# A change to a kernel

A Trainium2 kernel in Tile. Each change is traced through the code before it is run; then its result is given, and at the end why.

## The inputs

From the reference program:

~~~python
D_MODEL = 1024
BATCH = 1
SEQ = 256
DEPTH = 2
CTX_LEN = 256
GRID_W = 64
N_MIXERS = 4
N_MOD = 9
D_FF = 2816
EPS = 1e-6
NEG = -1e30
NA_HEADS = 16
NA_HD = D_MODEL // NA_HEADS
NA_WIN_R = 8
NA_WIN_C = 16
NA_QBLK_C = 16
NA_KBLK_C = NA_QBLK_C + NA_WIN_C
ML_HEADS = 4
ML_HD = D_MODEL // ML_HEADS
ML_CONV = 3
ML_CHUNK = 64
DA_HEADS = 8
DA_HD = D_MODEL // DA_HEADS // 2
DA_QBLK = 128
ROPE_BASE = 10000.0
GLA_HEADS = 4
GLA_DK = D_MODEL // 2 // GLA_HEADS
GLA_DV = D_MODEL // GLA_HEADS
GLA_RANK = 16
GLA_TAU = 16.0
GLA_CHUNK = 64
LAYERS_PER_MIXER = tuple((DEPTH - m + N_MIXERS - 1) // N_MIXERS for m in range(N_MIXERS))
kernel_name = 'hybrid_interleaved_diffusion_block'
_drawn_inputs = setup_inputs
def setup_inputs(seed: int = 0) -> dict:
    key = jax.random.key(seed)
    ks = jax.random.split(key, 32)
    D = D_MODEL
    n_na, n_ml, n_da, n_gla = LAYERS_PER_MIXER
    dk_t = GLA_HEADS * GLA_DK
    def nrm(i, shape, std):
        return std * jax.random.normal(ks[i], shape, jnp.float32)
    def gain(i, shape):
        return 1.0 + nrm(i, shape, 0.02)
    ig_b = nrm(14, (n_ml, 2, 1, ML_HEADS), 0.1)
    fg_b = jax.random.uniform(ks[15], (n_ml, 2, 1, ML_HEADS), jnp.float32, 3.0, 6.0)
    ml_gate_b = jnp.concatenate([ig_b, fg_b], axis=2).reshape(n_ml, 4 * ML_HEADS)
    return {
        'x': nrm(0, (BATCH, SEQ, D), 1.0),
        'c': nrm(1, (BATCH, D), 1.0),
        'ctx': nrm(2, (BATCH, CTX_LEN, D), 1.0),
        'c_ctx': nrm(3, (D,), 1.0),
        'ada_w': nrm(4, (DEPTH, D, N_MOD * D), 0.5 * D ** -0.5),
        'ada_b': nrm(5, (DEPTH, N_MOD * D), 0.01),
        'norm_g': gain(6, (DEPTH, 3, D)),
        'ffn_w13': nrm(7, (DEPTH, 2, D, 2 * D_FF), D ** -0.5),
        'ffn_w2': nrm(8, (DEPTH, 2, D_FF, D), D_FF ** -0.5),
        'final_g': gain(9, (D,)),
        'na_w_kvq': nrm(10, (n_na, D, 3 * D), D ** -0.5),
        'na_rpb': nrm(11, (n_na, NA_HEADS, 2 * NA_WIN_R - 1, 2 * NA_WIN_C - 1), 0.02),
        'na_w_o': nrm(12, (n_na, D, D), D ** -0.5),
        'ml_w_in': nrm(13, (n_ml, D, 4 * D + 4 * ML_HEADS), D ** -0.5),
        'ml_gate_b': ml_gate_b,
        'ml_conv_w': nrm(16, (n_ml, ML_CONV, 2 * D), ML_CONV ** -0.5),
        'ml_norm_g': gain(17, (n_ml, D)),
        'ml_w_o': nrm(18, (n_ml, D, D), D ** -0.5),
        'da_w_kvq': nrm(19, (n_da, D, 3 * D), D ** -0.5),
        'da_lam': nrm(20, (n_da, 4, DA_HD), 0.1),
        'da_norm_g': gain(21, (n_da, D)),
        'da_w_o': nrm(22, (n_da, D, D), D ** -0.5),
        'gla_w_in': nrm(23, (n_gla, D, 2 * dk_t + 2 * D + 2 * GLA_RANK), D ** -0.5),
        'gla_w_gate_up': nrm(24, (n_gla, 2, GLA_RANK, dk_t), GLA_RANK ** -0.5),
        'gla_b_gate': nrm(25, (n_gla, 2, dk_t), 0.1),
        'gla_norm_g': gain(26, (n_gla, D)),
        'gla_w_o': nrm(27, (n_gla, D, D), D ** -0.5),
    }
def setup_inputs(seed=0):
    import zlib
    import numpy as np
    out = dict(_drawn_inputs(seed))
    spreads = {}
    factors = {'ada_b': 4.582,
     'norm_g': 8.0,
     'final_g': 8.099,
     'na_rpb': 64.0,
     'ml_norm_g': 64.0,
     'ml_conv_w': 7.944}
    for name, (base, spread) in spreads.items():
        noise = np.random.default_rng([zlib.crc32(name.encode()), seed]).standard_normal(out[name].shape)
        drawn = base * np.exp(spread * noise) if base else spread * noise
        out[name] = __import__('jax').numpy.asarray(drawn.astype(out[name].dtype))
    for name, factor in factors.items():
        out[name] = (out[name] * factor).astype(out[name].dtype)
    return out
~~~

## The kernel

This version passes the check below. Parts that the changes do not touch are left out, as marked.

~~~python
from contextlib import ExitStack
import numpy as np
import concourse.bass as bass
import concourse.tile as tile
from concourse import mybir
from concourse.masks import make_identity
from concourse._compat import with_exitstack
F32 = mybir.dt.float32
F32R = mybir.dt.float32r
AF = mybir.ActivationFunctionType
ALU = mybir.AluOpType
AX = mybir.AxisListType
P = 128
D = 1024
KD = D // P
NL = 256
NT = 512
DFF = 2816
KF = DFF // P
GROUPS = ((0, 6), (6, 8), (14, 8))
EPS = 1e-6
NEG = -1e30
LAT, CTX = 0, 1
BOTH = (LAT, CTX)
NSPLIT = 4
ML_ORDER = "q0 q1 q2 o0 q3 o1 g k0 v0 k1 v1 k2 v2 k3 v3 o2 o3".split()
ML_NORM = "q1"
HALF = (slice(0, NL), slice(NL, NT))
@with_exitstack
def hybrid_block(ctx: ExitStack, tc: tile.TileContext, h_in, s_in, s_row, ada0, ada, ada_b, norm_g, final_g,
# ... lines 31 to 33 left out
    V, S, G, T = nc.vector, nc.scalar, nc.gpsimd, nc.tensor
    const = ctx.enter_context(tc.tile_pool(name="const", bufs=1))
    big = ctx.enter_context(tc.tile_pool(name="big", bufs=1))
    wp = ctx.enter_context(tc.tile_pool(name="wp", bufs=5))
    tmp = ctx.enter_context(tc.tile_pool(name="tmp", bufs=2))
    ps = ctx.enter_context(tc.tile_pool(name="ps", bufs=1, space=bass.MemoryType.PSUM))
    def acc(shape, name):
        return ps.tile(shape, F32, tag="acc", name=name, bufs=4)
    def ps_s(shape, name):
        return ps.tile(shape, F32, tag="s", name=name, bufs=2)
    def ps_t(shape, name):
        return ps.tile(shape, F32, tag="t", name=name, bufs=2)
    h = big.tile([P, KD, NT], F32, name="h")
    a_h = big.tile([P, KD, NT + 8], F32R, name="a_h")
    a_l = big.tile([P, KD, NT + 8], F32R, name="a_l")
    g_h = big.tile([P, KD, NT], F32R, name="g_h")
    g_l = big.tile([P, KD, NT], F32R, name="g_l")
    A = (a_h, a_l)
    GG = (g_h, g_l)
    sv = const.tile([P, KD, 32], F32, name="sv")
# ... lines 54 to 56 left out
    ab = const.tile([P, 2, 9, KD, 2], F32, name="ab")
    nc.scalar.dma_start(out=ab, in_=ada_b)
    ng = const.tile([P, 2, 3, KD, 2], F32, name="ng")
    nc.scalar.dma_start(out=ng, in_=norm_g)
    fg = const.tile([P, KD], F32, name="fg")
    nc.scalar.dma_start(out=fg, in_=final_g)
    S.activation(out=sv, in_=sv, func=AF.Silu)
    ident = const.tile([P, P], F32, name="ident")
    make_identity(nc, ident)
    ones = const.tile([P, P], F32, name="ones")
    V.memset(ones, 1.0)
    mhalf = const.tile([P, 2], F32, name="mhalf")
    V.memset(mhalf, -0.5)
    mod = [const.tile([P, 9, KD, 2], F32, name=f"mod{i}") for i in range(2)]
    gain = [const.tile([P, 3, KD, 2], F32, name=f"gain{i}") for i in range(2)]
    def quad_load(pool, q):
        us = []
        for kh in range(2):
            u = pool.tile([P, 4, 512], F32, tag="adaw", name=f"adaq{q}_{kh}", bufs=4)
            nc.sync.dma_start(out=u, in_=ada0[q, kh])
            us.append(u)
        return us
    def quad_sum(gt, kh, u):
        for kc in range(4):
            for j in range(4):
                MM(gt[32 * j:32 * j + 32, 0, :], sv[:, 4 * kh + kc, :], u[:, kc, j * P:(j + 1) * P],
                   start=(kh == 0 and kc == 0), stop=(kh == 1 and kc == 3))
    def quad_end(pool, gt, q):
        gs = pool.tile([P, P], F32, tag="gs", name=f"gs{q}", bufs=2)
        V.tensor_copy(out=gs, in_=gt[:, 0, :])
        T.transpose(out=gt[:, 1, :], in_=gs, identity=ident)
        k = slice(2 * q, 2 * q + 2)
        src = gt[:, 1, :].rearrange("p (k m c) -> p k m c", k=2, m=2)[:, :, :, 0:2]
        V.tensor_tensor(out=mod[0][:, 0:2, k, :].rearrange("p m k r -> p k m r"), in0=src,
                        in1=ab[:, 0, 0:2, k, :].rearrange("p m k r -> p k m r"), op=ALU.add)
        V.scalar_tensor_tensor(out=gain[0][:, 0, k, :], in0=mod[0][:, 1, k, :], scalar=1.0, in1=ng[:, 0, 0, k, :],
                               op0=ALU.add, op1=ALU.mult)
    def ada_items(pool, items, bufs):
        sb = pool.tile([P, 2, D], F32, name=f"sb_{items[0][0]}_{items[0][1]}", bufs=1)
        def first():
            nc.sync.dma_start(out=sb, in_=bass.AP(tensor=s_row.tensor, offset=s_row.offset, ap=[[0, P], [1, 2 * D]]))
            S.activation(out=sb, in_=sb, func=AF.Silu)
        def item(li, m, kp, nr):
            u = pool.tile([P, 2, D], F32, tag="adaw", name=f"ada{li}_{m}_{kp}", bufs=bufs)
            nc.sync.dma_start(out=u, in_=ada[li, m, kp])
            for j in range(2):
                for r in range(nr):
                    junk = pool.tile([P, D], F32, tag="junk", name=f"jk{li}_{m}_{kp}_{j}_{r}", bufs=1)
# ... lines 105 to 116 left out
    class Units:
        def __init__(self):
            self.todo, self.ready, self.at, self.raw = [], {}, 0, None
        def plan(self, key, src, n=1024, inner=P):
            self.todo.append((key, src, n, inner))
        def fetch(self):
            if self.raw is None and self.at < len(self.todo):
                key, src, n, c = self.todo[self.at]
                self.raw = wp.tile([P, 2, 1024], F32, tag="raw", name=f"raw_{key}", bufs=2)
                nc.sync.dma_start(out=self.raw[:, 0:src.shape[1], :n], in_=src)
        def load(self):
# ... lines 128 to 134 left out
            for i in range(parts):
                wh = wp.tile([P, 1024], F32R, tag="wh", name=f"wh_{key}_{i}")
                wl = wp.tile([P, 1024], F32R, tag="wl", name=f"wl_{key}_{i}")
# ... lines 138 to 142 left out
            return pins
        def get(self, key, ahead=True):
            while key not in self.ready:
                self.load()
            r = self.ready.pop(key)
            if ahead:
                self.load()
            else:
                self.fetch()
            return r
    units = Units()
    def MM(*args, **kw):
        ins = T.matmul(*args, **kw)
        if in_order:
            tc.keep_in_program_order(ins)
    in_order = []
    def mm3(o, w, x, ks, cols, first=True, last=True):
        ks = list(ks)
        n = 3 * len(ks)
        i = 0
        for k in ks:
            for wi, xi in ((0, 0), (0, 1), (1, 0)):
                MM(o, w[wi][:, k, :], x[xi][:, k, cols], start=(first and i == 0), stop=(last and i == n - 1))
                i += 1
    def spread(main, side):
        done = 0
        for i, f in enumerate(main):
            f()
            while done * len(main) < (i + 1) * len(side):
                side[done]()
                done += 1
    ssq = {}
    def stat(hf, m, tag, apart):
        hm = h[:, m, HALF[hf]]
        if m == 0:
            ssq[hf] = [tmp.tile([P, NL], F32, tag=f"ssq{hf}", name=f"ssq{hf}_{tag}", bufs=1)]
            S.activation(out=ssq[hf][0], in_=hm, func=AF.Square)
            return
        sq = tmp.tile([P, NL], F32, tag="sq", name=f"sq{hf}_{tag}_{m}", bufs=2)
        S.activation(out=sq, in_=hm, func=AF.Square)
        if m == KD - 1 and apart:
            ssq[hf].append(sq)
        else:
            V.tensor_tensor(out=ssq[hf][0], in0=ssq[hf][0], in1=sq, op=ALU.add)
    def rstd_diag(sqs, nfeat, tag):
# ... lines 188 to 191 left out
        ms = tmp.tile([P, 2], F32, tag="ms", name=f"ms_{tag}")
        V.tensor_scalar(out=ms, in0=st, scalar1=1.0 / nfeat, scalar2=EPS, op0=ALU.mult, op1=ALU.add)
        rs = tmp.tile([P, 2], F32, tag="rs", name=f"rs_{tag}")
        G.tensor_tensor(out=rs, in0=ms, in1=mhalf, op=ALU.pow)
        dg = tmp.tile([P, 2, P], F32, tag="dg", name=f"dg_{tag}", bufs=2)
# ... lines 197 to 199 left out
    def rstd_rows(dg, tag):
        bc = ps_s([P, NL], f"bc_{tag}")
        MM(bc, ones, dg.rearrange("p i c -> p (i c)"), start=True, stop=True)
        return bc
    def norm_k(li, n, hf, bc, k):
        tag = f"n{li}_{n}_{hf}_{k}"
        sh = mod[li][:, 3 * n, k, hf:hf + 1]
        u = tmp.tile([P, NL], F32, tag="u", name=f"u_{tag}", bufs=3)
        V.scalar_tensor_tensor(out=u, in0=h[:, k, HALF[hf]], scalar=gain[li][:, n, k, hf:hf + 1], in1=bc,
                               op0=ALU.mult, op1=ALU.mult)
        ah = a_h[:, k, HALF[hf]]
        S.activation(out=ah, in_=u, func=AF.Identity, bias=sh)
        V.scalar_tensor_tensor(out=a_l[:, k, HALF[hf]], in0=u, scalar=sh, in1=ah.bitcast(F32),
                               op0=ALU.add, op1=ALU.subtract)
    def norm_begin(li, n, hf):
        dg = rstd_diag(ssq[hf], D, f"n{li}_{n}_{hf}")
        def rest(ks=range(KD), bc=None):
            if bc is None:
                bc = rstd_rows(dg, f"n{li}_{n}_{hf}")
            for k in ks:
                norm_k(li, n, hf, bc, k)
            return bc
        return rest
    deferred = []
    def run_deferred():
        while deferred:
            deferred.pop(0)()
    anchor = [None]
    def residual(po, li, gm, m, hf, tag, do_stat):
        cols = HALF[hf]
        anchor[0] = V.scalar_tensor_tensor(out=h[:, m, cols], in0=po, scalar=mod[li][:, gm, m, hf:hf + 1],
                                           in1=h[:, m, cols], op0=ALU.mult, op1=ALU.add)
        if do_stat:
            stat(hf, m, tag, hf == CTX or do_stat == "end")
    def scaled(li, n, m):
        gn = gain[li][:, n, m, 0:1]
        hm, xh = h[:, m, HALF[LAT]], a_h[:, m, HALF[CTX]]
        S.activation(out=xh, in_=hm, func=AF.Copy, scale=gn)
        V.scalar_tensor_tensor(out=a_l[:, m, HALF[CTX]], in0=hm, scalar=gn, in1=xh.bitcast(F32), op0=ALU.mult,
                               op1=ALU.subtract)
    def out_proj(li, gm, nk, x, key, halves, nxt=None, begun=(), slot=None, raw=False):
        do_stat = nxt is not None
        nsplit = NSPLIT if do_stat and len(halves) == 2 else 0
        late = []
        full = slice(0, NT) if len(halves) == 2 else HALF[LAT]
        nf = full.stop
        for m in range(KD):
            if m < len(begun):
                po, w, k0 = begun[m]
            else:
                if m % 2 == 0:
                    ws = units.get(f"{key}_{m // 2}", not raw or m < KD - 2)
# ... lines 252 to 255 left out
                w, k0 = ws[m % 2], 0
                po = None
            if m < KD - nsplit:
                if m == 0 and not begun:
                    begun2 = []
                    for w_ in ws:
                        po = acc([P, nf], f"po_{key}_{len(begun2)}")
                        mm3(po, w_, x, range(nk - 1), full, last=False)
                        begun2.append(po)
                if m < 2 and not begun:
                    po, k0 = begun2[m], nk - 1
                if po is None:
                    po = acc([P, nf], f"po_{key}_{m}")
                mm3(po, w, x, range(k0, nk), full, first=(k0 == 0))
                for hf in halves:
                    residual(po[:, HALF[hf]], li, gm, m, hf, key, do_stat)
                if raw:
                    scaled(*nxt, m)
            else:
                po = acc([P, NL], f"pol_{key}_{m}")
                mm3(po, w, x, range(nk), HALF[LAT])
                residual(po, li, gm, m, LAT, key, do_stat)
                late.append((m, w))
        if not do_stat:
# ... lines 280 to 284 left out
        for i, (m, w) in enumerate(late):
            po = acc([P, NL], f"poc_{key}_{m}")
            mm3(po, w, x, range(nk), HALF[CTX])
            residual(po, li, gm, m, CTX, key, do_stat)
            if i == 0:
                rest = norm_begin(*nxt, LAT)
# ... lines 291 to 295 left out
    def ffn_units(f, halves):
        for gi, (j0, nj) in enumerate(GROUPS):
            for j in range(j0, j0 + nj):
                units.plan(f"f{f}u{j}", w13[f, j])
            for mp in range(KD // 2):
                units.plan(f"f{f}g{gi}_{mp}", w2[f][gi][mp], nj * P)
    def ffn(li, fi, halves, items, nxt, first=None):
# ... lines 303 to 305 left out
        with tc.tile_pool(name=f"ffn{f}", bufs=2) as fp:
            if items:
                prep, fill = ada_items(fp, items, 4 if first else 2)
            else:
                prep, fill = None, []
            def slot():
                if fill:
                    with tc.issue_after(anchor[0].ins):
                        fill.pop(0)()
            def glu(pg, pu, j, cols, nm):
                nn = cols.stop - cols.start
                sg = fp.tile([P, nn], F32, tag="sg", name=f"sg_{nm}")
                S.activation(out=sg, in_=pg, func=AF.Silu)
                gg = fp.tile([P, nn], F32, tag="gg", name=f"gg_{nm}")
                V.tensor_tensor(out=gg, in0=sg, in1=pu, op=ALU.mult)
                S.activation(out=g_h[:, j, cols], in_=gg, func=AF.Copy)
                anchor[0] = V.tensor_tensor(out=g_l[:, j, cols], in0=gg, in1=g_h[:, j, cols].bitcast(F32),
                                            op=ALU.subtract)
            def pair(ws, cols, nm, nouter, hook=None):
                nn = cols.stop - cols.start
                accs = [[acc([P, nn], f"p{x}_{tag}_{j}_{nm}") for x in "gu"] for j in range(2)]
                for k in range(nouter):
                    if hook:
                        hook(k)
                    for j in range(2):
                        for x in range(2):
                            mm3(accs[j][x], ws[j][x], A, [k], cols, first=(k == 0), last=False)
                for j in range(2):
                    for x in range(2):
                        mm3(accs[j][x], ws[j][x], A, range(nouter, KD), cols, first=(nouter == 0))
                    glu(accs[j][0], accs[j][1], j, cols, f"{tag}_{j}_{nm}")
            def raw_glu(pg, pu, j, bc, nm):
                sh = fp.tile([P, 2], F32, tag="sh", name=f"sh_{nm}")
                ts = []
                for x, pp in enumerate((pg, pu)):
                    V.tensor_copy(out=sh[:, x:x + 1], in_=pp[:, NL:NL + 1])
                    ts.append(fp.tile([P, NL], F32, tag=f"t{x}", name=f"t{x}_{nm}"))
                    V.tensor_tensor(out=ts[x], in0=pp[:, 0:NL], in1=bc, op=ALU.mult)
                S.activation(out=ts[0], in_=ts[0], func=AF.Silu, bias=sh[:, 0:1])
                V.scalar_tensor_tensor(out=ts[1], in0=ts[1], scalar=sh[:, 1:2], in1=ts[0], op0=ALU.add, op1=ALU.mult)
                gh = g_h[:, j, HALF[LAT]]
                S.activation(out=gh, in_=ts[1], func=AF.Copy)
                anchor[0] = V.tensor_tensor(out=g_l[:, j, HALF[LAT]], in0=ts[1], in1=gh.bitcast(F32), op=ALU.subtract)
            def raw_pair():
                cols = slice(NL, NT + 2)
                with tc.issue_after(anchor[0].ins):
                    ws = [units.get(f"{tag}u{j}") for j in range(2)]
# ... lines 353 to 357 left out
                bc = fp.tile([P, NL], F32, name="bc_rows", bufs=1)
# ... lines 359 to 366 left out
            elif first:
                hook = first(fp)
                ws = [units.get(f"{tag}u{j}") for j in range(2)]
                pair(ws, slice(0, NT), "a", 6, hook)
            else:
                ws = [units.get(f"{tag}u{j}") for j in range(2)]
                pair(ws, HALF[LAT], "l", 5, lambda k: run_deferred() if k == 3 else None)
                pair(ws, HALF[CTX], "c", 0)
            if prep:
                prep()
            slot()
            slot()
            cols = slice(0, NT) if len(halves) == 2 else slice(NL, NT + 2)
            for gi, (j0, nj) in enumerate(GROUPS):
                for j in range(nj):
# ... lines 382 to 389 left out
                    if len(halves) == 2:
                        glu(pg, pu, j, cols, f"{tag}_{ju}")
                    else:
                        raw_glu(pg, pu, j, bc, f"{tag}_{ju}")
                    if j < nj - 1:
                        slot()
                last = gi == len(GROUPS) - 1
                if last and nxt is None:
                    tail(fp, li, gm, nj, f"{tag}g{gi}")
                else:
                    out_proj(li, gm, nj, GG, f"{tag}g{gi}", halves, nxt if last else None, slot=None if last else slot)
            while fill:
                slot()
    def tail(fp, li, gm, nk, key):
        for m in range(KD):
            if m % 2 == 0:
                ws = units.get(f"{key}_{m // 2}")
            po = acc([P, NL], f"po_{key}_{m}")
            mm3(po, ws[m % 2], GG, range(nk), HALF[LAT])
            residual(po, li, gm, m, LAT, key, "end")
            S.activation(out=h[:, m, HALF[CTX]], in_=h[:, m, HALF[LAT]], func=AF.Copy, scale=fg[:, m:m + 1])
        bc = rstd_rows(rstd_diag(ssq[LAT], D, "fin"), "fin")
        for x in range(4):
            k = slice(2 * x, 2 * x + 2)
            o = fp.tile([P, 2, NL], F32, tag="fin", name=f"fin{x}", bufs=4)
            V.tensor_tensor(out=o, in0=h[:, k, HALF[CTX]], in1=bc.unsqueeze(1).to_broadcast([P, 2, NL]), op=ALU.mult)
            (nc.sync if x % 2 else nc.scalar).dma_start(out=out[:, k, :], in_=o)
    def na_units():
        for x in ("v0", "v1", 0, 1, 2, "v2", 3, 4, "v3", 5, 6, 7):
            if isinstance(x, int):
                units.plan(f"kq{x}", na_kq[x])
            else:
                units.plan(f"na{x}", na_v[int(x[1])], inner=NL)
        for mp in range(KD // 2):
            units.plan(f"nao_{mp}", na_o[mp])
    def v_tiles(ws, pv, j, tt):
        i = 0
        for k in range(KD):
            w = ws[k // 4]
            for xi, wi in ((0, 0), (0, 1), (1, 0)):
                MM(pv[:, j, :], A[xi][:, k, tt * P:(tt + 1) * P], w[wi][:, k % 4, :],
                         start=(i == 0), stop=(i == 3 * KD - 1))
                i += 1
    def v_steps(pool, key, bufs, vts, vi, split):
        st = {}
        def go(tt):
            if tt == 0:
                st["w"] = units.get(key)
                vts[vi] = [pool.tile([P, 4, NL], F32R if split else F32, tag=f"v{x}", name=f"{key}_{x}", bufs=bufs)
                           for x in range(1 + split)]
            if tt % 2 == 0:
                st["p"] = acc([P, 2, NL], f"{key}_p{tt}")
            v_tiles(st["w"], st["p"], tt % 2, tt)
            if tt % 2:
                vs = [v[:, tt - 1:tt + 1, :] for v in vts[vi]]
                S.activation(out=vs[0], in_=st["p"], func=AF.Copy)
                if split:
                    V.tensor_tensor(out=vs[1], in0=st["p"], in1=vs[0].bitcast(F32), op=ALU.subtract)
        return [(lambda tt=tt: go(tt)) for tt in range(4)]
    def na_layer(li):
        with tc.tile_pool(name="na", bufs=2) as np_:
            vts, qk = {}, {}
            vst = [v_steps(np_, f"nav{i}", 2, vts, i, False) for i in range(4)]
            def proj_steps(hp):
                st = {}
                def part(x, ks):
                    if x == 0 and ks.start == 0:
                        st["w"] = units.get(f"kq{hp}")
                        b = np_.tile([P, 2, 6, 64], F32, tag="bias", bufs=1, name=f"bias{hp}")
                        nc.scalar.dma_start(out=b, in_=na_b[hp])
                        qk[hp] = {"b": b}
                    if ks.start == 0:
                        st["p"] = acc([P, NT], f"pkq{hp}_{x}")
                    pp = st["p"]
                    mm3(pp, st["w"][x], A, ks, slice(0, NT), first=(ks.start == 0), last=(ks.stop == KD))
                    if ks.stop < KD:
                        return
                    lo, hi = slice(0, 64), slice(64, P)
                    d = qk[hp]
                    if x == 0:
                        ka = np_.tile([P, NT], F32R, tag="ka", bufs=1, name=f"ka{hp}")
                        kb = np_.tile([P, NT], F32R, tag="kb", bufs=1, name=f"kb{hp}")
                        kl = np_.tile([P, NT], F32R, tag="kl", bufs=1, name=f"kl{hp}")
                        S.activation(out=ka[lo], in_=pp[lo], func=AF.Copy)
                        S.activation(out=kb[hi], in_=pp[hi], func=AF.Copy)
                        V.tensor_tensor(out=kl[lo], in0=pp[lo], in1=ka[lo].bitcast(F32), op=ALU.subtract)
                        V.tensor_tensor(out=kl[hi], in0=pp[hi], in1=kb[hi].bitcast(F32), op=ALU.subtract)
                        S.activation(out=ka[hi], in_=pp[lo], func=AF.Copy)
                        S.activation(out=kb[lo], in_=pp[hi], func=AF.Copy)
                        d["k"], d["kl"] = (ka, kb), kl
                    else:
                        qa = np_.tile([P, NT], F32R, tag="qa", bufs=1, name=f"qa{hp}")
                        qb = np_.tile([P, NT], F32R, tag="qb", bufs=1, name=f"qb{hp}")
                        S.activation(out=qa[lo], in_=pp[lo], func=AF.Copy, scale=0.125)
                        S.activation(out=qb[hi], in_=pp[hi], func=AF.Copy, scale=0.125)
                        V.scalar_tensor_tensor(out=qa[hi], in0=pp[lo], scalar=0.125, in1=qa[lo].bitcast(F32),
                                               op0=ALU.mult, op1=ALU.subtract)
                        V.scalar_tensor_tensor(out=qb[lo], in0=pp[hi], scalar=0.125, in1=qb[hi].bitcast(F32),
                                               op0=ALU.mult, op1=ALU.subtract)
                        d["q"] = (qa, qb)
                return [(lambda x=x, ks=ks: part(x, ks)) for x in range(2) for ks in
                        (range(0, 3), range(3, 6), range(6, 8))]
            def attn_steps(hp):
                order = ((0, 0), (0, 1), (1, 0), (1, 1), (0, 2), (1, 2))
                prs, pts = {}, {}
                def score(x):
                    hh, i = order[x]
                    hd = 2 * hp + hh
                    d = qk[hp]
                    rows = slice(64 * hh, 64 * hh + 64)
                    q, k, kl = d["q"][hh], d["k"][hh], d["kl"]
                    sp = ps_s([P, NT], f"sp{hd}_{i}")
                    pr = np_.tile([P, NT], F32, tag="pr", name=f"pr{hd}_{i}", bufs=2)
                    nm = np_.tile([P, 2], F32, tag="nm", name=f"nm{hd}_{i}")
                    sm = np_.tile([P, 2], F32, tag="sm", name=f"sm{hd}_{i}")
                    prs[x] = pr
                    if i < 2:
                        t = slice(i * P, (i + 1) * P)
                        MM(sp, q[:, t], k, start=True, stop=False)
                        MM(sp, q[rows, t], kl[rows, :], start=False, stop=True)
                        j0 = 2 - 2 * i
                        V.tensor_tensor(out=sp[:, 0:NL], in0=sp[:, 0:NL],
                                        in1=d["b"][:, hh, j0:j0 + 4, :].rearrange("p j c -> p (j c)"), op=ALU.add)
                        V.tensor_reduce(out=nm[:, 0:1], in_=sp, axis=AX.X, op=ALU.max, negate=True)
                        S.activation(out=pr, in_=sp, func=AF.Exp, bias=nm[:, 0:1], accum_out=sm[:, 0:1])
                        V.reciprocal(out=sm[:, 0:1], in_=sm[:, 0:1])
                        V.tensor_scalar(out=pr, in0=pr, scalar1=sm[:, 0:1], scalar2=None, op0=ALU.mult)
                        return
                    for ii in range(2):
                        t = slice(NL + ii * P, NL + (ii + 1) * P)
                        c = slice(ii * NL, (ii + 1) * NL)
                        MM(sp[:, c], q[:, t], k[:, NL:NT], start=True, stop=False)
                        MM(sp[:, c], q[rows, t], kl[rows, NL:NT], start=False, stop=True)
                    V.tensor_reduce(out=nm, in_=sp.rearrange("p (i c) -> p i c", i=2), axis=AX.X, op=ALU.max,
                                    negate=True)
                    for ii in range(2):
                        c = slice(ii * NL, (ii + 1) * NL)
                        S.activation(out=pr[:, c], in_=sp[:, c], func=AF.Exp, bias=nm[:, ii:ii + 1],
                                     accum_out=sm[:, ii:ii + 1])
                    V.reciprocal(out=sm, in_=sm)
                    for ii in range(2):
                        c = slice(ii * NL, (ii + 1) * NL)
                        V.tensor_scalar(out=pr[:, c], in0=pr[:, c], scalar1=sm[:, ii:ii + 1], scalar2=None, op0=ALU.mult)
                def flip(x):
                    hh, i = order[x]
                    hd = 2 * hp + hh
                    pr = prs[x]
                    tp = ps_t([P, 4, P], f"tp{hd}_{i}")
                    for kb in range(4):
                        T.transpose(out=tp[:, kb, :], in_=pr[:, kb * P:(kb + 1) * P], identity=ident)
                    if i == 0:
                        pts[hh] = np_.tile([P, 4, NL], F32, tag=f"pt{hh}", name=f"pt{hd}", bufs=1)
                    if i < 2:
                        V.tensor_copy(out=pts[hh][:, :, i * P:(i + 1) * P], in_=tp)
                    else:
                        ptc = np_.tile([P, 2, NL], F32, tag=f"ptc{hh}", name=f"ptc{hd}", bufs=1)
                        S.activation(out=ptc.rearrange("p k (i c) -> p i k c", i=2),
                                     in_=tp.rearrange("p (i k) c -> p i k c", i=2), func=AF.Copy)
                        pts[2 + hh] = ptc
                def pv():
                    po = acc([P, NT], f"pat{hp}")
                    vt = vts[hp // 2][0]
                    vc = (hp % 2) * P
                    for kb in range(4):
                        for hh in range(2):
                            MM(po[64 * hh:64 * hh + 64, 0:NL], vt[:, kb, vc + 64 * hh:vc + 64 * hh + 64],
                                     pts[hh][:, kb, :], start=(kb == 0), stop=(kb == 3))
                    for kb in range(2):
                        for hh in range(2):
                            MM(po[64 * hh:64 * hh + 64, NL:NT], vt[:, 2 + kb, vc + 64 * hh:vc + 64 * hh + 64],
                                     pts[2 + hh][:, kb, :], start=(kb == 0), stop=(kb == 1))
                    S.activation(out=g_h[:, hp, :], in_=po, func=AF.Copy)
                    V.tensor_tensor(out=g_l[:, hp, :], in0=po, in1=g_h[:, hp, :].bitcast(F32), op=ALU.subtract)
                return [lambda: score(0), lambda: score(1), lambda: (score(2), flip(0)),
                        lambda: (score(3), flip(1)), lambda: (score(4), flip(2)), lambda: (score(5), flip(3)),
                        lambda: flip(4), lambda: flip(5), pv]
            begun = []
            def wo_begin():
                res = []
                def go(m, ks):
                    if ks.start == 0:
                        if m % 2 == 0:
                            begun_unit[:] = [units.get(f"nao_{m // 2}")]
                        begun.append((acc([P, NT], f"po_nao_{m}"), begun_unit[0][m % 2], KD - 1))
                    mm3(begun[m][0], begun[m][1], GG, ks, slice(0, NT), first=(ks.start == 0), last=False)
                for m in range(3):
                    for ks in (range(0, 2), range(2, 5), range(5, 7)):
                        res.append(lambda m=m, ks=ks: go(m, ks))
                return res
            vst[0][0]()
            vst[0][1]()
            run_deferred()
# ... lines 582 to 588 left out
            side = {0: proj_steps(1), 1: proj_steps(2), 2: vst[2] + proj_steps(3), 3: proj_steps(4),
                    4: vst[3] + proj_steps(5), 5: proj_steps(6), 6: proj_steps(7), 7: wo_begin()}
            for hp in range(KD):
                spread(attn_steps(hp), side[hp])
            out_proj(li, 5, KD, GG, "nao", BOTH, (li, 2), begun=begun)
    def ml_units():
        for x in ML_ORDER:
            if x == "g":
                units.plan("mlg", ml_g)
                continue
            src = {"o": ml_og, "q": ml_q, "k": ml_k, "v": ml_v}[x[0]]
            units.plan(f"ml{x}", src[int(x[1])], inner=NL if x[0] == "v" else P)
        for mp in range(KD // 2):
            units.plan(f"mlwo_{mp}", ml_o[mp])
    def ml_layer(li):
        with tc.tile_pool(name="ml", bufs=2) as mp_, tc.tile_pool(name="mlc", bufs=1) as mc:
            cw = mc.tile([P, 16, 3], F32, name="cw")
            nc.scalar.dma_start(out=cw, in_=ml_cw)
            gb = mc.tile([P, 1], F32, name="gb")
            nc.scalar.dma_start(out=gb, in_=ml_gb)
            hg = mc.tile([P, KD], F32, name="hg")
            nc.scalar.dma_start(out=hg, in_=ml_ng)
            mask = mc.tile([P, 2, P], F32, name="mlmask")
            nc.scalar.dma_start(out=mask, in_=ml_mask)
            q_h, q_l = g_h[:, :, HALF[CTX]], g_l[:, :, HALF[CTX]]
            osg = h[:, :, HALF[CTX]]
            f0, f1 = slice(0, 32), slice(32, 64)
            def conv_silu(pp, ch, segs, nm):
                y = mp_.tile([P, segs, NL], F32, tag="cy", name=f"cy_{nm}")
                p3 = pp.rearrange("p (s c) -> p s c", s=segs)
                S.activation(out=y, in_=p3, func=AF.Copy, scale=cw[:, ch, 1:2])
                V.scalar_tensor_tensor(out=y[:, :, 1:], in0=p3[:, :, 0:NL - 1], scalar=cw[:, ch, 0:1], in1=y[:, :, 1:],
                                       op0=ALU.mult, op1=ALU.add)
                V.scalar_tensor_tensor(out=y[:, :, 0:NL - 1], in0=p3[:, :, 1:], scalar=cw[:, ch, 2:3],
                                       in1=y[:, :, 0:NL - 1], op0=ALU.mult, op1=ALU.add)
                S.activation(out=y, in_=y, func=AF.Silu)
                return y.rearrange("p s c -> p (s c)")
            def q_part(hd):
                for i, w in enumerate(units.get(f"mlq{hd}")):
                    pp = acc([P, NL], f"mpq{hd}_{i}")
                    mm3(pp, w, A, range(KD), HALF[LAT])
                    ch = 2 * hd + i
                    y = conv_silu(pp, 8 + ch, 1, f"q{hd}_{i}")
                    S.activation(out=q_h[:, ch, :], in_=y, func=AF.Copy)
                    V.tensor_tensor(out=q_l[:, ch, :], in0=y, in1=q_h[:, ch, :].bitcast(F32), op=ALU.subtract)
            vts, kks, begun, readouts = {}, {}, [], {}
            vst = [v_steps(mp_, f"mlv{i}", 2, vts, i, True) for i in range(4)]
            def k_steps(hd):
                st = {}
                def go(i, ks):
                    if ks.start == 0:
                        if i == 0:
                            st["w"] = units.get(f"mlk{hd}")
                            kks[hd] = [mp_.tile([P, 2, NT], F32R, tag=f"k{x}", name=f"mk{x}_{hd}", bufs=1) for x in range(2)]
                        st["p"] = acc([P, NT], f"mpk{hd}_{i}")
                    mm3(st["p"], st["w"][i], A, ks, slice(0, NT), first=(ks.start == 0), last=(ks.stop == KD))
                    if ks.stop == KD:
                        kk = kks[hd]
                        y = conv_silu(st["p"], 2 * hd + i, 2, f"k{hd}_{i}")
                        S.activation(out=kk[0][:, i, :], in_=y, func=AF.Copy)
                        V.tensor_tensor(out=kk[1][:, i, :], in0=y, in1=kk[0][:, i, :].bitcast(F32), op=ALU.subtract)
                return [(lambda i=i, ks=ks: go(i, ks)) for i in range(2) for ks in (range(0, 4), range(4, 8))]
            def og_steps(hd):
                st = {}
                def go(i):
                    if i == 0:
                        st["w"] = units.get(f"mlo{hd}")
                    pp = acc([P, NL], f"mpo{hd}_{i}")
                    mm3(pp, st["w"][i], A, range(KD), HALF[LAT])
                    S.activation(out=osg[:, 2 * hd + i, :], in_=pp, func=AF.Sigmoid)
                return [lambda: go(0), lambda: go(1)]
            def wo_begin():
                res = []
                def go(m, ks):
                    if ks.start == 0:
                        if m % 2 == 0:
                            begun_unit[:] = [units.get(f"mlwo_{m // 2}")]
                        begun.append((acc([P, NL], f"po_mlwo_{m}"), begun_unit[0][m % 2], 6))
                    mm3(begun[m][0], begun[m][1], GG, ks, HALF[LAT], first=(ks.start == 0), last=False)
                for ks in (range(0, 4), range(4, 6)):
                    for m in range(2):
                        res.append(lambda m=m, ks=ks: go(m, ks))
                return res + [lambda: go(2, range(0, 6))]
            for x in ML_ORDER[:ML_ORDER.index("g")]:
                if x[0] == "q":
                    q_part(int(x[1]))
                else:
                    for f in og_steps(int(x[1])):
                        f()
                if x == ML_NORM:
                    run_deferred()
            pg = acc([P, NT], "pgate")
            mm3(pg, units.get("mlg")[0], A, range(KD), slice(0, NT))
            gx = mp_.tile([P, NT], F32, tag="ee", name="gx", bufs=4)
            S.activation(out=gx, in_=pg, func=AF.Identity, bias=gb[:, 0:1])
            R = slice(64, 128)
            e = mp_.tile([P, NT], F32, tag="ee", name="ge", bufs=4)
            u = mp_.tile([P, NT], F32, tag="ee", name="gu", bufs=4)
            ln = mp_.tile([P, NT], F32, tag="ee", name="gln", bufs=4)
# ... lines 688 to 690 left out
            S.activation(out=ln[R], in_=u[R], func=AF.Ln)
            V.scalar_tensor_tensor(out=e[R], in0=u[R], scalar=1.0, in1=e[R], op0=ALU.subtract, op1=ALU.subtract)
            V.tensor_tensor(out=ln[R], in0=ln[R], in1=e[R], op=ALU.subtract)
            lf = mp_.tile([64, NT], F32, tag="o", name="lf", bufs=2)
            V.scalar_tensor_tensor(out=lf, in0=gx[R], scalar=0.0, in1=ln[R], op0=ALU.min, op1=ALU.subtract)
            b = mp_.tile([64, NT], F32, tag="o2", name="b", bufs=1)
            on2 = ones[0:64, 0:1].to_broadcast([64, NL])
# ... lines 698 to 702 left out
            bt = mc.tile([64, 1], F32, name="btot")
            V.tensor_copy(out=bt[f0], in_=b[f0, NT - 1:NT])
            V.tensor_copy(out=bt[f1], in_=b[f1, NL:NL + 1])
            c = mp_.tile([64, NT], F32, tag="wtl", name="c", bufs=1)
            V.tensor_tensor(out=c, in0=gx[0:64], in1=b, op=ALU.subtract)
            V.tensor_scalar(out=c[:, NL:], in0=c[:, NL:], scalar1=bt[:, 0:1], scalar2=None, op0=ALU.add)
            chl = mc.tile([P, NT], F32R, name="chl")
            S.activation(out=chl[0:64], in_=c, func=AF.Copy)
            V.tensor_tensor(out=chl[64:P], in0=c, in1=chl[0:64].bitcast(F32), op=ALU.subtract)
            ident2 = mc.tile([P, 64], F32, name="ident2")
            V.tensor_tensor(out=ident2, in0=ident[:, 0:64], in1=ident[:, 64:P], op=ALU.add)
            m0 = mc.tile([64, 1], F32, name="m0")
            V.tensor_reduce(out=m0, in_=c[:, NL:], axis=AX.X, op=ALU.max)
            xx = mp_.tile([64, 2, NL], F32, tag="wth", name="xx", bufs=1)
            mm = mp_.tile([64, NL], F32, tag="cy", name="mm")
# ... lines 718 to 724 left out
            tmx = mc.tile([P, 2, 2, 64], F32, name="tmx")
            def gate_cols():
                tp = ps_t([P, 4, 64], "tpx")
                for j in range(2):
                    for tt in range(2):
                        T.transpose(out=tp[:, 2 * j + tt, :], in_=xx[:, j, tt * P:(tt + 1) * P],
                                    identity=ident[0:64, 0:64])
                V.tensor_copy(out=tmx.rearrange("p j t c -> p (j t) c"), in_=tp)
            def attn_steps(hd):
                ees, den, w0s, x = {}, {}, {}, {}
                def decay(d):
                    cb = ps_s([P, NT], f"cb{hd}_{d}")
                    r = 32 * d + hd
                    sel = mp_.tile([P, P], F32R, tag="sel", name=f"sel{hd}_{d}", bufs=2)
                    V.tensor_copy(out=sel, in_=ident2[:, r:r + 1].to_broadcast([P, P]))
                    MM(cb, sel, chl, start=True, stop=True)
                    for tt in (1 - d, d):
                        ee = mp_.tile([P, NT], F32, tag="ee", name=f"ee{hd}_{d}_{tt}", bufs=4)
# ... lines 743 to 746 left out
                        elif d:
                            S.activation(out=ee[:, P:], in_=cb[:, P:], func=AF.Exp, bias=off)
                        else:
                            G.memset(ee[:, P:NL], 0.0)
                            S.activation(out=ee[:, 0:P], in_=blk, func=AF.Exp, bias=off)
                            S.activation(out=ee[:, NL:], in_=cb[:, NL:], func=AF.Exp, bias=off)
                        ees[tt, d] = ee
                def score(tt):
                    if tt == 0:
                        den[0] = mp_.tile([P, 2, 2], F32, tag="den", name=f"den{hd}")
                    sp = acc([P, NT], f"msp{hd}_{tt}")
                    kk = kks[hd]
                    n = 0
                    for i in range(2):
                        for q, k in ((q_h, 0), (q_h, 1), (q_l, 0)):
                            MM(sp, q[:, 2 * hd + i, tt * P:(tt + 1) * P], kk[k][:, i, :], start=(n == 0), stop=(n == 5))
                            n += 1
                    for d in range(2):
                        c = slice(P if tt and d else 0, NT)
                        ee = ees[tt, d][:, c]
                        V.scalar_tensor_tensor(out=ee, in0=sp[:, c], scalar=0.0625, in1=ee, op0=ALU.mult,
                                               op1=ALU.mult, accum_out=den[0][:, tt, d:d + 1])
                def combine():
                    dn = den[0]
                    ad = mp_.tile([P, 2, 2], F32, tag="ad", name=f"ad{hd}")
                    V.scalar_tensor_tensor(out=ad, in0=dn, scalar=-1.0, in1=dn, op0=ALU.mult, op1=ALU.max)
                    V.tensor_tensor(out=dn, in0=ad, in1=tmx[:, 1, :, hd:hd + 33:32], op=ALU.max)
                    V.reciprocal(out=dn, in_=dn)
                    for tt in range(2):
                        w0 = ees[tt, 0]
                        S.activation(out=w0, in_=w0, func=AF.Copy, scale=dn[:, tt, 0:1])
                        c = slice(P * tt, NT)
                        V.scalar_tensor_tensor(out=w0[:, c], in0=ees[tt, 1][:, c], scalar=dn[:, tt, 1:2], in1=w0[:, c],
                                               op0=ALU.mult, op1=ALU.add)
                def flip(tt):
                    if tt == 0:
                        x["wt"] = [mp_.tile([P, 4, NL], F32R, tag=f"wt{y}", name=f"wt{y}{hd}", bufs=1) for y in "hl"]
                    tw = ps_t([P, 4, P], f"tw{hd}_{tt}")
                    for kb in range(4):
                        T.transpose(out=tw[:, kb, :], in_=ees[tt, 0][:, kb * P:(kb + 1) * P], identity=ident)
                    th, tl = (t[:, :, tt * P:(tt + 1) * P] for t in x["wt"])
                    S.activation(out=th, in_=tw, func=AF.Copy)
                    V.tensor_tensor(out=tl, in0=tw, in1=th.bitcast(F32), op=ALU.subtract)
                def pv():
                    po = acc([P, 2, NL], f"mpv_{hd}")
                    vt, wt = vts[hd], x["wt"]
                    for i in range(2):
                        n = 0
                        for kb in range(4):
                            for vi, wi in ((0, 0), (0, 1), (1, 0)):
                                MM(po[:, i, :], vt[vi][:, kb, i * P:(i + 1) * P], wt[wi][:, kb, :], start=(n == 0),
                                   stop=(n == 11))
                                n += 1
                    o = mp_.tile([P, 2, NL], F32, tag="o", name=f"mo{hd}", bufs=2)
                    S.activation(out=o, in_=po, func=AF.Copy)
                    s2 = mp_.tile([P, 2, NL], F32, tag="o2", name=f"ms{hd}", bufs=1)
                    S.activation(out=s2, in_=o, func=AF.Square)
                    if hd < 3:
                        V.tensor_tensor(out=s2[:, 0, :], in0=s2[:, 0, :], in1=s2[:, 1, :], op=ALU.add)
                    x["o"], x["s2"] = o, s2
                def readout():
                    o = x["o"]
                    bc = rstd_rows(x["dg"], f"hn{hd}")
                    for i in range(2):
                        ch = 2 * hd + i
                        V.scalar_tensor_tensor(out=o[:, i, :], in0=o[:, i, :], scalar=hg[:, ch:ch + 1], in1=bc,
                                               op0=ALU.mult, op1=ALU.mult)
                        V.tensor_tensor(out=o[:, i, :], in0=o[:, i, :], in1=osg[:, ch, :], op=ALU.mult)
                        gh = g_h[:, ch, HALF[LAT]]
                        S.activation(out=gh, in_=o[:, i, :], func=AF.Copy)
                        V.tensor_tensor(out=g_l[:, ch, HALF[LAT]], in0=o[:, i, :], in1=gh.bitcast(F32), op=ALU.subtract)
                def dg():
                    x["dg"] = rstd_diag([x["s2"][:, i, :] for i in range(1 if hd < 3 else 2)], NL, f"hn{hd}")
# ... lines 820 to 843 left out
    def first(fp):
# ... lines 845 to 849 left out
        for hf in BOTH:
            sq = []
            for x in range(4):
                sq.append(fp.tile([P, 2, NL], F32, tag="sg" if x < 2 else "gg", name=f"sq_{hf}_{x}"))
# ... lines 854 to 856 left out
            ssq[hf] = [tmp.tile([P, NL], F32, tag=f"ssq{hf}", name=f"ssq{hf}_in", bufs=1),
                       tmp.tile([P, NL], F32, tag="sq", name=f"sq{hf}_in", bufs=2)]
# ... lines 859 to 873 left out
        def norms(q):
            if q:
                gt = ps_t([P, 2, P], f"gt{q}")
                for kh in range(2):
                    quad_sum(gt, kh, qs[q][kh])
                quad_end(fp, gt, q)
            for k in (2 * q, 2 * q + 1):
                for hf in BOTH:
                    norm_k(0, 0, hf, bcs[hf], k)
# ... lines 883 to 891 left out
def _feat(v):
    v = np.asarray(v)
    return np.moveaxis(v.reshape(v.shape[:-1] + (KD, P)), -1, 0)
def _cols(w, chunks):
    k = w.shape[0] // P
    t = w.reshape(k, P, -1, P)[:, :, chunks, :]
    return t.transpose(1, 2, 0, 3)
def _units(w, groups):
    return np.stack([_cols(w, g).reshape(P, len(g), -1) for g in groups])
# ... lines 901 to 926 left out
    def vunits(w):
        return w.reshape(2, 4, P, 4, NL).transpose(3, 2, 0, 1, 4).reshape(4, P, 2, 1024)
# ... lines 929 to 957 left out
def build(tc, aps, out):
    aps = dict(aps)
    w2g = [aps.pop(f"w2_{i}") for i in range(len(GROUPS))]
    w2 = [[w2g[gi][f] for gi in range(len(GROUPS))] for f in range(4)]
    hybrid_block(tc, w2=w2, out=out, **aps)
_NAMES = ["x", "c", "ctx", "c_ctx", "ada_w", "ada_b", "norm_g", "ffn_w13", "ffn_w2", "final_g", "na_w_kvq", "na_rpb",
          "na_w_o", "ml_w_in", "ml_gate_b", "ml_conv_w", "ml_norm_g", "ml_w_o"]
def kernel(**inputs):
# ... lines 966 to 969 left out
    aps = {k: nc.dram_tensor(f"in_{k}", a.shape, mybir.dt.from_np(a.dtype), kind="ExternalInput").ap()
           for k, a in arrays.items()}
    out = nc.dram_tensor("out", (P, KD, NL), F32, kind="ExternalOutput").ap()
# ... lines 973 to 978 left out
~~~

## The check

Each version is built for the chip and then run in the instruction-level simulator with its race detector on. The run must end, and the outputs must be finite and agree with the reference within bounds. A version can fail by a data race, a semaphore race, a deadlock, NaN or inf, wrong values, a read of memory that it has not written, or a refusal by the build. The simulator fills memory that was never written with NaN and refuses most reads of bytes that still belong to an earlier tile. Tile gives a tile its slot at its first write; tiles of one tag take their slots in the order in which the code first writes them, while other ready work may be reordered; a deadlock over slots is found when the kernel is built. The race detector takes semaphore waits and drains, with what follows from them, as order. Queue order serves between TensorE's matmuls and transposes, except in the row-tile case below; on another engine it does not order a compute instruction's write after an earlier compute instruction's read, whatever the distance. It also counts as data races, when nothing orders them, two engines on one PSUM bank and 32-partition quadrant, reads included; two matmuls from different row tiles of one tiling mode into one bank and quadrant; and two Pool instructions in which different Q7 cores both read or both write the same 16 partitions, the cores being counted from each operand's start partition. A wait on an engine's compute instruction covers its earlier compute instructions. Most reads of SBUF or PSUM bytes last written under another tensor's name are refused, padding included.

## Change 1, to the kernel above

~~~diff
--- before.py
+++ after.py
@@ -450,6 +450,9 @@
         with tc.tile_pool(name="na", bufs=2) as np_:
             vts, qk = {}, {}
             vst = [v_steps(np_, f"nav{i}", 2, vts, i, False) for i in range(4)]
+            kls = [np_.tile([P, NT], F32R, tag=f"kl{x}", name=f"kl{x}", bufs=1) for x in "ab"]
+            V.memset(kls[0][64:P].bitcast(F32), 0.0)
+            V.memset(kls[1][0:64].bitcast(F32), 0.0)
             def proj_steps(hp):
                 st = {}
                 def part(x, ks):
@@ -469,14 +472,13 @@
                     if x == 0:
                         ka = np_.tile([P, NT], F32R, tag="ka", bufs=1, name=f"ka{hp}")
                         kb = np_.tile([P, NT], F32R, tag="kb", bufs=1, name=f"kb{hp}")
-                        kl = np_.tile([P, NT], F32R, tag="kl", bufs=1, name=f"kl{hp}")
                         S.activation(out=ka[lo], in_=pp[lo], func=AF.Copy)
                         S.activation(out=kb[hi], in_=pp[hi], func=AF.Copy)
-                        V.tensor_tensor(out=kl[lo], in0=pp[lo], in1=ka[lo].bitcast(F32), op=ALU.subtract)
-                        V.tensor_tensor(out=kl[hi], in0=pp[hi], in1=kb[hi].bitcast(F32), op=ALU.subtract)
+                        V.tensor_tensor(out=kls[0][lo], in0=pp[lo], in1=ka[lo].bitcast(F32), op=ALU.subtract)
+                        V.tensor_tensor(out=kls[1][hi], in0=pp[hi], in1=kb[hi].bitcast(F32), op=ALU.subtract)
                         S.activation(out=ka[hi], in_=pp[lo], func=AF.Copy)
                         S.activation(out=kb[lo], in_=pp[hi], func=AF.Copy)
-                        d["k"], d["kl"] = (ka, kb), kl
+                        d["k"] = (ka, kb)
                     else:
                         qa = np_.tile([P, NT], F32R, tag="qa", bufs=1, name=f"qa{hp}")
                         qb = np_.tile([P, NT], F32R, tag="qb", bufs=1, name=f"qb{hp}")
@@ -496,8 +498,7 @@
                     hh, i = order[x]
                     hd = 2 * hp + hh
                     d = qk[hp]
-                    rows = slice(64 * hh, 64 * hh + 64)
-                    q, k, kl = d["q"][hh], d["k"][hh], d["kl"]
+                    q, k, kl = d["q"][hh], d["k"][hh], kls[hh]
                     sp = ps_s([P, NT], f"sp{hd}_{i}")
                     pr = np_.tile([P, NT], F32, tag="pr", name=f"pr{hd}_{i}", bufs=2)
                     nm = np_.tile([P, 2], F32, tag="nm", name=f"nm{hd}_{i}")
@@ -506,7 +507,7 @@
                     if i < 2:
                         t = slice(i * P, (i + 1) * P)
                         MM(sp, q[:, t], k, start=True, stop=False)
-                        MM(sp, q[rows, t], kl[rows, :], start=False, stop=True)
+                        MM(sp, q[:, t], kl, start=False, stop=True)
                         j0 = 2 - 2 * i
                         V.tensor_tensor(out=sp[:, 0:NL], in0=sp[:, 0:NL],
                                         in1=d["b"][:, hh, j0:j0 + 4, :].rearrange("p j c -> p (j c)"), op=ALU.add)
@@ -519,7 +520,7 @@
                         t = slice(NL + ii * P, NL + (ii + 1) * P)
                         c = slice(ii * NL, (ii + 1) * NL)
                         MM(sp[:, c], q[:, t], k[:, NL:NT], start=True, stop=False)
-                        MM(sp[:, c], q[rows, t], kl[rows, NL:NT], start=False, stop=True)
+                        MM(sp[:, c], q[:, t], kl[:, NL:NT], start=False, stop=True)
                     V.tensor_reduce(out=nm, in_=sp.rearrange("p (i c) -> p i c", i=2), axis=AX.X, op=ALU.max,
                                     negate=True)
                     for ii in range(2):
~~~

### Trace

1. The diff, hunk by hunk.
- Hunk 1: in `na_layer`, two tiles `kls[0]` (tag `kla`) and `kls[1]` (tag `klb`), each [P, 512] F32R with `bufs=1`, are allocated once. VectorE zeroes partitions 64..127 of the first and 0..63 of the second.
- Hunk 2: the tile `kl{hp}` (tag `kl`) per head pair goes. Its two subtracts now write `kls[0][lo]` and `kls[1][hi]`. `d["kl"]` is gone.
- Hunk 3: `score` takes `kls[hh]`, and `rows` is gone.
- Hunks 4 and 5: the second matmul of each score contracts over 128 partitions instead of 64, over columns 0..511 for `i < 2` and 256..511 for `i == 2`. PSUM tag `s` is the target as before.

2. Arithmetic for hh=0. `qa[lo]` holds the rounded q and `qa[hi]` the remainder. `kls[0][lo]` holds the remainder of k and `kls[0][hi]` is zero. The full product is q_h·k_l + q_l·0, which equals the old half contraction. For hh=1, `qb[hi]` is the rounded q, `qb[lo]` the remainder, `kls[1][hi]` the k remainder and `kls[1][0:64]` zero. That is the same result, so within one head pair the algebra is right.

3. Are all 128 partitions written under these names before the first read? `kls[0]`: 64..127 by the memset, 0..63 by the first subtract. `kls[1]`: 0..63 by the memset, 64..127 by the subtract. No later write touches the zero halves. Nothing here is unwritten once `proj_steps(0)` has run; its call sits in the left-out lines of `na_layer`, but `qk[0]` is filled nowhere else.

4. Legality of the operands. The memsets write SBUF from partition 64 or 0 through a 4-byte view, which VectorE may do. The subtracts have one PSUM input and one SBUF input, and `kls[1][hi]` starts at 64, like `kb[hi]`. The matmul has `q[:, t]` [128,128] and `kls` [128,512], both F32R, giving one bank of 512 fp32. The row tile is now the same as for the first matmul, so no row-tile clash arises. Whether the builder objects to an F32R operand partly written through an F32 view is not shown by any line; the Trainium skill does not say.

5. Space. Two tiles of 2048 bytes replace one, so the pool grows by 2 KiB per partition. The pool `ml` visibly holds more (v0/v1 16 KiB, k0/k1 8 KiB, ee 8 KiB, wth/wtl 8 KiB and others) than `na` does (about 37 KiB), so `na` does not look like the peak. This closes.

6. The lifetime changed: formerly each head pair had its own tile, now one tile is rewritten. Does the rewrite for hp+1 come before the last reads for hp in code order? `spread(attn_steps(0), side[0])` has 9 main steps and 6 side steps, and its condition is `done * 9 < (i + 1) * 6`.
- i=0: 0<6, side 0 (x=0, k 0..2).
- i=1: 9<12, side 1 (x=0, k 3..5).
- i=2: 18<18 is false.
- i=3: 18<24, side 2 (x=0, k 6..7), which ends with the writes of `ka1`, `kb1`, `kls[0][lo]` and `kls[1][hi]`.
- i=4: main step `score(4), flip(2)`, which reads `kls[0]`. i=5: `score(5), flip(3)`, which reads `kls[1]`.
So the rewrite for head pair 1 is traced before scores 4 and 5 of head pair 0.

7. How did the old code stand this? `ka1`, `kb1` and `kl1` were separate tiles with `bufs=1`. Their first writes waited for the slots of `ka0`, `kb0` and `kl0`, while scores 4 and 5 depended only on head pair 0's tiles and were ready. They were scheduled first, the old tiles were released, and the writes followed. `pkq1_0` merely stayed in its `acc` slot meanwhile.

8. Now the dependences. `kls` is one tile, so the read in `score(4)`, traced after the write, takes a read-after-write edge on
`V.tensor_tensor(out=kls[0][lo], in0=pp[lo], in1=ka[lo].bitcast(F32), ...)` of hp=1. If that ordering could be scheduled, scores 4 and 5 of pair 0 (context rows) would add q of heads 0 and 1 times the k remainder of heads 2 and 3. That is a value fault.

9. Can it be scheduled? The subtract reads `ka1[lo]`, written by `S.activation(out=ka[lo], ...)`. That is the first write of `ka1`, and with `bufs=1` it needs the slot of `ka0`. The slot is freed only after all accessors of `ka0`. Among them are the `score(4)` matmuls `MM(sp[:, c], q[:, t], k[:, NL:NT], start=True, stop=False)` for ii=0 and ii=1.
- MM1(ii=0) reads `ka0` and is free to go.
- MM2(ii=0) reads `kls[0]`, so it waits for the hp=1 subtract.
- MM1(ii=1) reads `ka0` and follows MM2(ii=0) in the code, in the same bank of the same tile `sp0_2`.

10. May MM1(ii=1) overtake MM2(ii=0)? Their columns are disjoint (256..511 against 0..255), but the bank is one. MM1(ii=1) has `start=True`, and the Trainium skill's PSUM page states that this clears the written-bits of the whole 2 KiB bank over its quadrants. Overtaking would therefore make MM2(ii=0) overwrite its partial sum rather than add. Tile tracks dependences by bank and gives two TensorE instructions on one bank queue order, so MM1(ii=1) stays behind MM2(ii=0).

11. The cycle: MM2(ii=0) of score 4 waits for the `kls[0]` subtract of pair 1. That waits for the write of `ka1`, which waits for the release of `ka0`. The release waits for MM1(ii=1), which is behind MM2(ii=0). The same ring runs through `kb0`, `kb1` and `kls[1]` for score 5. No other ready work can break it, because `ka` has only one slot.

12. Other trips. hp=2 has 10 side steps: the write of `ka3` is side 6, reached at i=5, after `score(5)` was traced, so nothing there crosses. hp=1, 3, 5 and 6 have no more side steps than hp=0 (proj_steps alone, 6), with the same crossing. hp=4 has vst[3] in front and matches hp=2. The first ring is already met at hp=0. The `qa`/`qb` writes come at side 5, i=7, behind score 5.

13. Weighing. The zero halves, shapes and algebra close. The fault is the shared `kls` rewritten in code order before scores 4 and 5. With `ka` and `kb` at `bufs=1` it closes a ring over slots, which the build's scheduler should find. Should the bank order in step 10 not be kept as an edge, the ring would open, and the overtaking described there would be a fault of its own. The forecast is a deadlock at build, with wrong values as the alternative.

Verdict before the run: it deadlocks (chance of passing: 4 in 100).

### Result

The version deadlocked.

~~~text
DeadlockException: Deadlock detected!
Tile ka1_3490 (needed by I-3492, InstActivation from kernel.py::475) is waiting for a slot of tag 'ka' of pool 'na' (bufs=1); all of that tag's slots are held by ka0_3357.
Tile bias2_3620 (needed by I-3621, InstDMACopy from kernel.py::462) is waiting for a slot of tag 'bias' of pool 'na' (bufs=1); all of that tag's slots are held by bias1_3417.
Tile qa1_3578 (needed by I-3580, InstActivation from kernel.py::485) is waiting for a slot of tag 'qa' of pool 'na' (bufs=1); all of that tag's slots are held by qa0_3390.
Tile pkq2_1_3722 (needed by I-3723, InstMatmult from kernel.py::155) is waiting for a slot of tag 'acc' of pool 'ps' (bufs=4); all of that tag's slots are held by pat0_3584, pkq1_0_3419, pkq1_1_3519, pkq2_0_3622.
Tile wh_kq4_0_3815 (needed by I-3817, InstActivation from kernel.py::138) is waiting for a slot of tag 'wh' of pool 'wp' (bufs=5); all of that tag's slots are held by wh_kq2_1_3326, wh_kq3_0_3612, wh_kq3_1_3616, wh_nav2_0_3409, wh_nav2_1_3413.
Tile raw_kq5_4127 (needed by I-4128, InstDMACopy from kernel.py::126) is waiting for a slot of tag 'raw' of pool 'wp' (bufs=2); all of that tag's slots are held by raw_kq4_3813, raw_nav3_3970.
If the tiles on a line above must be live at the same time, raise bufs= for their tag or give some of them another tag.
  line 974, in kernel: with tile.TileContext(nc) as tc:
~~~

## Trying a fix

Step 11's ring is the message's first line: `ka1_3490` needs the only `ka` slot, held by `ka0_3357`; the other lines are work queued behind it. The repair can keep pair 1's remainders off pair 0's tiles. Two sets, chosen by `hp % 2`, do so and need no repeated memsets.

~~~diff
--- before.py
+++ after.py
@@ -451,7 +451,8 @@
             vts, qk = {}, {}
             vst = [v_steps(np_, f"nav{i}", 2, vts, i, False) for i in range(4)]
-            kls = [np_.tile([P, NT], F32R, tag=f"kl{x}", name=f"kl{x}", bufs=1) for x in "ab"]
-            V.memset(kls[0][64:P].bitcast(F32), 0.0)
-            V.memset(kls[1][0:64].bitcast(F32), 0.0)
+            kls = [[np_.tile([P, NT], F32R, tag=f"kl{x}{s}", name=f"kl{x}{s}", bufs=1) for x in "ab"] for s in range(2)]
+            for s in range(2):
+                V.memset(kls[s][0][64:P].bitcast(F32), 0.0)
+                V.memset(kls[s][1][0:64].bitcast(F32), 0.0)
             def proj_steps(hp):
                 st = {}
@@ -475,6 +476,6 @@
                         S.activation(out=ka[lo], in_=pp[lo], func=AF.Copy)
                         S.activation(out=kb[hi], in_=pp[hi], func=AF.Copy)
-                        V.tensor_tensor(out=kls[0][lo], in0=pp[lo], in1=ka[lo].bitcast(F32), op=ALU.subtract)
-                        V.tensor_tensor(out=kls[1][hi], in0=pp[hi], in1=kb[hi].bitcast(F32), op=ALU.subtract)
+                        V.tensor_tensor(out=kls[hp % 2][0][lo], in0=pp[lo], in1=ka[lo].bitcast(F32), op=ALU.subtract)
+                        V.tensor_tensor(out=kls[hp % 2][1][hi], in0=pp[hi], in1=kb[hi].bitcast(F32), op=ALU.subtract)
                         S.activation(out=ka[hi], in_=pp[lo], func=AF.Copy)
                         S.activation(out=kb[lo], in_=pp[hi], func=AF.Copy)
@@ -499,5 +500,5 @@
                     hd = 2 * hp + hh
                     d = qk[hp]
-                    q, k, kl = d["q"][hh], d["k"][hh], kls[hh]
+                    q, k, kl = d["q"][hh], d["k"][hh], kls[hp % 2][hh]
                     sp = ps_s([P, NT], f"sp{hd}_{i}")
                     pr = np_.tile([P, NT], F32, tag="pr", name=f"pr{hd}_{i}", bufs=2)
~~~

Pair hp+1 writes the other set, so scores 4 and 5 of pair hp no longer wait for it. The same set is rewritten for hp+2 only during pair hp+1, after every score of pair hp in the code. Four tiles take 8 KiB, bringing `na` to about 43 KiB, still below `ml`. The remaining risk is a refusal of the F32-view zeroes or a fault that the deadlock hid; both look small. Chance of passing: 90 in 100.

The patched version passed the check.

The pass confirms that the two sets open the ring and that the F32-view zeroes are accepted; the patched version was not run on a chip. The patch cures the fault for the check and keeps the zero halves written once and the full 128-row contraction. It gives up 4 KiB per partition against the failing version, 39 to 43 KiB in `na`. The printed code shows no other place to mend.

## Why change 1 failed

The deciding rules are Tile's: a slot is released only after all accessors of its tile, and a read depends on the last write traced before it. Before the change, `kl{hp}` was one tile per head pair, so `score(4)` and `score(5)` depended on pair 0 alone and could finish with `ka0` and `kb0` before pair 1's writes. The edge of step 10, between the matmuls for ii=0 and ii=1 in one bank, remains an inference that the message does not print.

On a chip. The build stops while the instructions are being ordered, so no program exists and nothing reaches a chip.

The trace in hindsight. The forecast of a deadlock was right. Steps 6 to 11 decided it, and step 12's recount also holds: for hp=2, side 6 comes at i=5, after `score(5)`. The `na` tiles sum to 37 KiB before the change, as step 5 says. Step 3 rested on the left-out call of `proj_steps(0)`. The result settles step 13's alternative: the build stopped, so no wrong values were computed. The patched version avoids the value fault of step 8 too, since consecutive head pairs use different sets.

To carry over. When a tile made per iteration is hoisted and shared, trace the interleaving of steps: a later iteration's rewrite traced before an earlier iteration's last read gives that read the wrong writer, and single-slot tiles feeding the rewrite can close a cycle.
